# A change to a kernel

A Trainium2 kernel in Tile. Each change is traced through the code before it is run; then its result is given, and at the end why.

## The inputs

From the reference program:

~~~python
D_MODEL = 1024
BATCH = 1
SEQ = 1024
DEPTH = 1
N_HEADS_MLA = 8
QK_NOPE_DIM = 64
QK_ROPE_DIM = 32
V_HEAD_DIM = 64
Q_LORA_RANK = 384
KV_LORA_RANK = 256
D_MLA = N_HEADS_MLA * V_HEAD_DIM
N_CONV_GROUPS = 4
CONV_GROUP_DIM = 64
D_CONV = N_CONV_GROUPS * CONV_GROUP_DIM
CONV_WIDTH = 3
N_FOURIER_GROUPS = 4
FOURIER_GROUP_DIM = 64
D_FOURIER = N_FOURIER_GROUPS * FOURIER_GROUP_DIM
D_MIX = D_MLA + D_CONV + D_FOURIER
IN_SPLITS = (Q_LORA_RANK, KV_LORA_RANK, QK_ROPE_DIM, D_CONV, D_CONV, D_CONV, D_FOURIER)
D_IN = sum(IN_SPLITS)
N_EXPERT_GROUPS = 4
EXPERTS_PER_GROUP = 8
TOP_K_IN_GROUP = 2
D_EXPERT = 256
Q_BLOCK = 128
ROPE_THETA = 10000.0
LN_EPS = 1e-5
RMS_EPS = 1e-6
DEEPNORM_ALPHA = (2.0 * DEPTH) ** 0.25
DEEPNORM_BETA = (8.0 * DEPTH) ** -0.25
kernel_name = 'hybrid_mla_conv_fourier_hmoe_deepnorm_encoder'
_drawn_inputs = setup_inputs
def setup_inputs(seed: int = 0) -> dict:
    key = jax.random.key(seed)
    ks = jax.random.split(key, 24)
    f32 = jnp.float32
    L = DEPTH
    def nrm(k, shape, scale):
        return jax.random.normal(k, shape, f32) * scale
    return {
        'x': nrm(ks[0], (BATCH, SEQ, D_MODEL), 1.0),
        'ln_in_g': 1.0 + nrm(ks[1], (D_MODEL,), 0.02),
        'ln_in_b': nrm(ks[2], (D_MODEL,), 0.02),
        'w_in': nrm(ks[3], (L, D_MODEL, D_IN), D_MODEL ** -0.5),
        'g_q': 1.0 + nrm(ks[4], (L, Q_LORA_RANK), 0.02),
        'g_kv': 1.0 + nrm(ks[5], (L, KV_LORA_RANK), 0.02),
        'w_uq': nrm(ks[6], (L, Q_LORA_RANK, N_HEADS_MLA, QK_NOPE_DIM + QK_ROPE_DIM), Q_LORA_RANK ** -0.5),
        'w_ukv': nrm(ks[7], (L, KV_LORA_RANK, N_HEADS_MLA, QK_NOPE_DIM + V_HEAD_DIM), KV_LORA_RANK ** -0.5),
        'w_conv': nrm(ks[8], (L, CONV_WIDTH, D_CONV), CONV_WIDTH ** -0.5),
        'w_out': nrm(ks[9], (L, D_MIX, D_MODEL), DEEPNORM_BETA * D_MIX ** -0.5),
        'ln1_g': 1.0 + nrm(ks[10], (L, D_MODEL), 0.02),
        'ln1_b': nrm(ks[11], (L, D_MODEL), 0.02),
        'w_group': nrm(ks[12], (L, D_MODEL, N_EXPERT_GROUPS), D_MODEL ** -0.5),
        'b_group': nrm(ks[13], (L, N_EXPERT_GROUPS), 0.01),
        'w_router': nrm(ks[14], (L, D_MODEL, N_EXPERT_GROUPS, EXPERTS_PER_GROUP), D_MODEL ** -0.5),
        'b_router': nrm(ks[15], (L, N_EXPERT_GROUPS, EXPERTS_PER_GROUP), 0.01),
        'w_gate': nrm(ks[16], (L, N_EXPERT_GROUPS, EXPERTS_PER_GROUP, D_MODEL, D_EXPERT), D_MODEL ** -0.5),
        'w_up': nrm(ks[17], (L, N_EXPERT_GROUPS, EXPERTS_PER_GROUP, D_MODEL, D_EXPERT), D_MODEL ** -0.5),
        'w_down': nrm(ks[18], (L, N_EXPERT_GROUPS, EXPERTS_PER_GROUP, D_EXPERT, D_MODEL), DEEPNORM_BETA * D_EXPERT ** -0.5),
        'ln2_g': 1.0 + nrm(ks[19], (L, D_MODEL), 0.02),
        'ln2_b': nrm(ks[20], (L, D_MODEL), 0.02),
    }
def setup_inputs(seed=0):
    import zlib
    import numpy as np
    out = dict(_drawn_inputs(seed))
    spreads = {}
    factors = {'g_q': 8.0,
     'g_kv': 8.0,
     'b_group': 23.43,
     'b_router': 23.319,
     'ln2_g': 8.057,
     'ln2_b': 8.361}
    for name, (base, spread) in spreads.items():
        noise = np.random.default_rng([zlib.crc32(name.encode()), seed]).standard_normal(out[name].shape)
        drawn = base * np.exp(spread * noise) if base else spread * noise
        out[name] = jnp.asarray(drawn.astype(out[name].dtype))
    for name, factor in factors.items():
        out[name] = (out[name] * factor).astype(out[name].dtype)
    return out
~~~

## The kernel

This version passes the check below. Parts that the changes do not touch are left out, as marked.

~~~python
import numpy as np
from concourse import bass, mybir
F32 = mybir.dt.float32
F32R = mybir.dt.float32r
BF16 = mybir.dt.bfloat16
I32 = mybir.dt.int32
U32 = mybir.dt.uint32
AF = mybir.ActivationFunctionType
ALU = mybir.AluOpType
AX = mybir.AxisListType
PSUM = bass.MemoryType.PSUM
DRAM = bass.MemoryType.DRAM
P = 128
NTOK = 1024
D = 1024
NT = NTOK // P
KD = D // P
H = 8
QR = 384
KVR = 256
NE = 32
BLK = P
NOV = 15
EMPTY = 4096.0
ALPHA = 2.0 ** 0.25
SCALE = 96 ** -0.5
LN_EPS = 1e-5
RMS_EPS = 1e-6
# ... lines 29 to 35 stand in the diff
    c["ident"] = np.eye(P, dtype=np.float32)
    inv = (1.0 / (np.float32(10000.0) ** (np.arange(0, 32, 2, dtype=np.float32) / np.float32(32)))).astype(np.float32)
    ang = (np.arange(NTOK, dtype=np.float32)[:, None] * inv[None, :]).astype(np.float32).astype(np.float64)
    cos, sin = np.cos(ang).T, np.sin(ang).T
    c["ropec"] = np.ascontiguousarray(np.tile(np.concatenate([cos, cos], 0), (4, 1)).astype(np.float32))
    c["ropes"] = np.ascontiguousarray(np.tile(np.concatenate([-sin, sin], 0), (4, 1)).astype(np.float32))
    b = np.arange(NF).reshape(2, P)
    k2 = np.arange(NF)
    ft = np.zeros((RF, P, 2, 2, NF))
    for k1 in range(RF):
        for be in range(2):
# ... lines 47 to 50 left out
    c["ft"] = ft.astype(np.float32).reshape(RF, P, 4 * NF)
    i = np.arange(64)
    th = 2 * np.pi * ((i[:, None] * i[None, :]) % 64) / 64
    bd = np.zeros((P, 2, P))
    for g in range(2):
        s = slice(64 * g, 64 * g + 64)
        bd[s, 0, s] = np.cos(th) / 256
# ... lines 58 to 71 stand in the diff
    z = {"x": a["x"].reshape(NTOK, D)}
    w = a["w_in"][0]
    bc = 672
    order = [w[:, 384:512], w[:, 512:640], w[:, 0:128], w[:, 128:256], w[:, 256:384], w[:, 1440:1568], w[:, 1568:1696]]
    for j in range(2):
        for s in (1, 2, 0):
            lo = bc + 256 * s + 128 * j
# ... lines 79 to 89 left out
    def wqt(cols):
        return cols.reshape(3, P, P).transpose(1, 0, 2).reshape(P, 3 * P)
    qt = [wqt(wq[:, 2 * hp:2 * hp + 2, :64].reshape(QR, P)) for hp in range(4)]
    qt += [wqt(wq[:, 4 * j:4 * j + 4, 64:].reshape(QR, P)) for j in range(2)]
    z["wq"] = np.stack(qt)
# ... lines 95 to 101 stand in the diff
    z["br"] = np.concatenate([a["b_router"][0].reshape(-1), a["b_group"][0]])[None]
    gu = np.concatenate([a["w_gate"][0].reshape(NE, KD, P, 256), a["w_up"][0].reshape(NE, KD, P, 256)], -1)
    z["wgu"] = gu.transpose(0, 2, 1, 3).reshape(NE, P, KD * 512)
    z["wd"] = a["w_down"][0].reshape(NE, 2, P, D).transpose(0, 2, 1, 3).reshape(NE, P, 2 * D)
    z.update(constants())
    return {k: np.ascontiguousarray(v) for k, v in z.items()}
def build(tc, nc, A, dbg=None, stop=None):
    import contextlib
    V, S, G, T = nc.vector, nc.scalar, nc.gpsimd, nc.tensor
    ctx = contextlib.ExitStack()
    cp = ctx.enter_context(tc.tile_pool(name="cp", bufs=1))
    tp = ctx.enter_context(tc.tile_pool(name="tp", bufs=1))
    sp = ctx.enter_context(tc.tile_pool(name="sp", bufs=2))
    dp = ctx.enter_context(tc.tile_pool(name="dp", bufs=1, space=DRAM))
    pp = ctx.enter_context(tc.tile_pool(name="pp", bufs=1, space=PSUM))
    SLOTS = {"W": 7, "H": 16, "L": 10, "O": 8, "M": 6}
    def dump(name, ap):
        if dbg and name in dbg:
            nc.sync.dma_start(A[name], ap)
    def f32(ap):
        return ap.bitcast(F32)
    def big(tag, name, dt=F32, shape=(P, 1024)):
        return tp.tile(list(shape), dt, name=name, tag=tag, bufs=SLOTS[tag])
    def acc(name="acc"):
        return pp.tile([P, 1024], F32, name=name, tag="acc", bufs=3)
    def sm(name="sm"):
        return pp.tile([P, 512], F32, name=name, tag="sm", bufs=2)
    def s2(name, shape=(P, 512)):
        return sp.tile(list(shape), F32, name=name, tag="s2", bufs=4)
    def qtile(name, dt=F32):
        return sp.tile([P, 512], dt, name=name, bufs=1)
    def split(src, hi, lo):
        S.activation(hi, src, AF.Copy)
        V.tensor_sub(lo, src, f32(hi))
    def mm3(out, lh, ll, rh, rl, start, stop):
# ... lines 137 to 142 stand in the diff
        return slice(t * P, (t + 1) * P)
    ident = cp.tile([P, P], F32, name="ident")
    nc.scalar.dma_start(ident, A["ident"])
    vec = cp.tile([P, 43], F32, name="vec")
    nc.scalar.dma_start(vec, A["vec"])
# ... lines 148 to 150 left out
    eps = cp.tile([P, 2], F32, name="eps")
    V.memset(eps[:, 0:1], LN_EPS)
    V.memset(eps[:, 1:2], RMS_EPS)
    ones = cp.tile([P, P], F32, name="ones")
    V.memset(ones, 1.0)
# ... lines 156 to 161 stand in the diff
        st = sp.tile([P, 2, 6], F32, name="st", bufs=4)
        for j in range(2):
            V.bn_stats(st[:, j], src[:, half(j)])
        mv = sp.tile([P, 2], F32, name="mv", bufs=4)
        V.bn_aggr(mv, st)
        rs = sp.tile([P, 1], F32, name="rs", bufs=4)
        S.activation(rs, mv[:, 1:2], AF.Sqrt, bias=eps[:, 0:1])
# ... lines 169 to 174 left out
    def load_w(j):
        n = 512 if j == "pe" else 1024
        raw = big("W", "wr", F32, (P, n))
        nc.sync.dma_start(raw, A["wpe"] if j == "pe" else A["wt"][j])
        wts[j] = [raw, n]
    def split_w(j):
        raw, n = wts[j]
        wh, wl = big("W", "wh", F32R, (P, n)), big("W", "wl", F32R, (P, n))
# ... lines 183 to 205 left out
    def scaled_residual(t):
        al = big("M", "al")
# ... lines 208 to 211 left out
        ps = sm("tr")
# ... lines 213 to 215 left out
        S.activation(h, ps, AF.Identity, bias=lnb[:, k:k + 1], scale=lng[:, k:k + 1])
        V.tensor_copy(hh[k][:, half(hf_)], h)
        V.tensor_sub(hl[k][:, half(hf_)], h, f32(hh[k][:, half(hf_)]))
    IP = {}
    def inproj_half(j, i):
        wh, wl = wts[j]
# ... lines 222 to 244 left out
    for k in range(KD):
        transp(1, k)
    S.activation(ag, ag, AF.Copy, scale=ALPHA)
    S.activation(ab, ab, AF.Copy, scale=ALPHA)
    for t in range(NT):
        scaled_residual(t)
    inproj_half(5, 1)
    split_w(0)
    inproj_half(6, 1)
    load_w(1)
    oT = [None] * 8
    fu = []
    def fourier_in(ct, ps):
        fT = big("L", "fT")
        S.activation(fT, ps, AF.Copy)
        av = [big("L", "fa", F32, (P, 4, 256)) for _ in range(2)]
        for t in range(8):
            ps = sm("fc")
            T.matmul(ps[:, :256], fT[:, tok(t)], bd, start=True, stop=True)
            S.activation(av[t // 4][:, t % 4], ps[:, :256], AF.Copy)
        return av
    def butterfly(av):
# ... lines 267 to 278 left out
        G.tensor_tensor(us[1][:, :, 0:128], m_[:, :, 0:128], mm_[:, :, 128:256], ALU.subtract)
        G.tensor_tensor(us[1][:, :, 128:256], m_[:, :, 128:256], mm_[:, :, 0:128], ALU.add)
        G.tensor_tensor(us[3][:, :, 0:128], m_[:, :, 0:128], mm_[:, :, 128:256], ALU.add)
        G.tensor_tensor(us[3][:, :, 128:256], m_[:, :, 128:256], mm_[:, :, 0:128], ALU.subtract)
        fu.append(us)
    ft = {}
    def load_ft(k1):
        ft[k1] = big("W", "ftab", F32, (P, 2, 2, NF))
        nc.sync.dma_start(ft[k1].rearrange("p a b n -> p (a b n)"), A["ft"][k1])
    def fourier_out(k1, ct):
        if oT[6 + ct] is None:
            oT[6 + ct] = big("O", "oF")
        ov = oT[6 + ct].rearrange("p (k r) -> p r k", r=RF)
        ps = sm("fy")
        n = 0
        for be in range(2):
            for ri in range(2):
                T.matmul(ps[:, :NF], fu[ct][k1][:, be, 128 * ri:128 * ri + 128], ft[k1][:, be, ri], start=n == 0,
                         stop=n == 3)
                n += 1
        S.activation(ov[:, k1], ps[:, :NF], AF.Copy)
    fa0 = fourier_in(0, IP[5])
    inproj_half(0, 0)
    fa1 = fourier_in(1, IP[6])
    inproj_half(0, 1)
    split_w(1)
    load_w(2)
    class Latent:
# ... lines 307 to 317 left out
        def norm(self):
# ... lines 319 to 360 left out
    V.tensor_mul(kr, IP["pe"][0:32], ropek[0])
    V.tensor_mul(k2, IP["pe"][32:64], ropek[1])
    V.tensor_add(kr, kr, k2)
    S.activation(kr, kr, AF.Copy, scale=SCALE)
    krs = big("O", "krs")
    krh, krl = krs[0:32], krs[32:64]
    S.activation(krh.bitcast(F32R), kr, AF.Copy)
    V.tensor_sub(krl, kr, krh)
    split_w(7)
    load_w(8)
    cvs = {}
    inproj(7)
    cvs[0] = big("O", "cs")
    S.activation(cvs[0], IP[7], AF.Copy)
    cq = lq.done()
    split_w(8)
    load_w(9)
    def conv_mid(j, ps):
        up = big("O", "up")
        V.tensor_mul(up, ps, cvs[j])
        y = big("O", "oC")
        V.tensor_scalar(y, up, wconv[:, 3 * j + 1:3 * j + 2], None, op0=ALU.mult)
        V.scalar_tensor_tensor(y[:, 1:], up[:, :NTOK - 1], wconv[:, 3 * j:3 * j + 1], y[:, 1:], op0=ALU.mult, op1=ALU.add)
        V.scalar_tensor_tensor(y[:, :NTOK - 1], up[:, 1:], wconv[:, 3 * j + 2:3 * j + 3], y[:, :NTOK - 1],
                               op0=ALU.mult, op1=ALU.add)
        oT[4 + j] = y
    inproj(8)
    conv_mid(0, IP[8])
    split_w(9)
    load_w(10)
    inproj(9)
    V.tensor_mul(oT[4], IP[9], oT[4])
    split_w(10)
    load_w(11)
    inproj(10)
    cvs[1] = big("O", "cs")
    S.activation(cvs[1], IP[10], AF.Copy)
    split_w(11)
    load_w(12)
    inproj(11)
    conv_mid(1, IP[11])
    split_w(12)
    def load_kv(name, tag):
        raw = big("W", name + "r")
        nc.sync.dma_start(raw, A[name])
        rv = raw.rearrange("p (a k c) -> p a k c", k=2, c=P if name == "wk" else 512)
        for k in range(2):
            G.tensor_scalar(rv[:, :, k], rv[:, :, k], gkv[:, k:k + 1], 0.0, op0=ALU.mult, op1=ALU.add)
        h_, l_ = big(tag, name + "h", F32R), big(tag, name + "l", F32R)
        split(raw, h_, l_)
        return h_, l_
    wvh, wvl = load_kv("wv", "W")
    wkh, wkl = load_kv("wk", "M")
    inproj(12)
    V.tensor_mul(oT[5], IP[12], oT[5])
    for n, (ch, cl) in enumerate(ckv + cq):
        dump(f"cn{n}", f32(ch))
# ... lines 418 to 435 stand in the diff
        for k in range(3):
            G.tensor_scalar(raw[:, tok(k)], raw[:, tok(k)], gq[:, k:k + 1], 0.0, op0=ALU.mult, op1=ALU.add)
        wh, wl = qtile("wqh", F32R)[:, :3 * P], qtile("wql", F32R)[:, :3 * P]
        split(raw, wh, wl)
        return wh, wl
    def qproj(w):
        ps = acc("qp")
        for i in range(2):
            for k in range(3):
                mm3(ps[:, half(i)], w[0][:, tok(k)], w[1][:, tok(k)], cq[k][0][:, half(i)], cq[k][1][:, half(i)],
                    k == 0, k == 2)
        return ps
    def qnope(hp, ps):
        d = sets[hp % 2]
        S.activation(d["QE"][0:64], ps[0:64], AF.Copy)
        V.tensor_sub(d["QEl"][0:64], ps[0:64], f32(d["QE"][0:64]))
        S.activation(d["QO"][64:128], ps[64:128], AF.Copy)
        V.tensor_sub(d["QOl"][64:128], ps[64:128], f32(d["QO"][64:128]))
# ... lines 454 to 466 stand in the diff
        d = sets[hp % 2]
        rh, rl = pes[hp // 2]
        b = 64 * (hp % 2)
        S.activation(d["QE"][64:96], f32(rh[b:b + 32]), AF.Copy)
        V.tensor_copy(d["QEl"][64:96], f32(rl[b:b + 32]))
        if hp == 0:
            G.tensor_copy(d["QO"][0:32], rh[b + 32:b + 64])
        else:
            S.activation(d["QO"][0:32], f32(rh[b + 32:b + 64]), AF.Copy)
        V.tensor_copy(d["QOl"][0:32], f32(rl[b + 32:b + 64]))
    def kproj(hp):
        ps = acc("kp")
        for i in range(2):
            for k in range(2):
                ks = slice(hp * 256 + k * P, hp * 256 + (k + 1) * P)
# ... lines 482 to 497 left out
    def max_tile(h, t):
        q, _, k, _ = operands(h)
        r, z, m = rows(h)
        if t == 0:
            G.memset(f32(q[z]), 0.0)
            mxs[h] = sp.tile([P, NT], F32, name="mx")
        ps = acc("mp")
        for i in range(2):
            T.matmul(ps[:, half(i)], q[r, tok(t)], k[r, half(i)], start=True, stop=True)
        V.tensor_reduce(mxs[h][:, t:t + 1], ps, AX.X, ALU.max)
    def max_rows(h):
        q = operands(h)[0]
        m = rows(h)[2]
        ps = sm("mt")
        T.transpose(ps[0:NT, 0:P], mxs[h], ident)
        V.tensor_tensor(q[m].rearrange("r (t j) -> r t j", t=NT),
                        negi[:, :, None].to_broadcast([NT, NT, P]),
                        ps[0:NT, None, 0:P].to_broadcast([NT, NT, P]), ALU.mult)
    def vproj(t):
        ps = acc("vp")[:, 0:512] if t == 7 else sm("vp")
        for k in range(2):
            mm3(ps, ckv[k][0][:, tok(t)], ckv[k][1][:, tok(t)], wvh[:, half(k)], wvl[:, half(k)], k == 0, k == 1)
        S.activation(vv[t // 2][:, t % 2], ps, AF.Copy)
    pvs, prob, ssums = {}, {}, {}
    def score(h, t):
        q, ql, k, kl = operands(h)
        r = rows(h)[0]
        ps = acc("sc")
# ... lines 526 to 535 left out
    def pv(h, t):
        if t == 0:
            pvs[h] = sm("pv")
        p = prob.pop((h, t))
        for i in range(2):
            T.matmul(pvs[h][64 * i:64 * i + 64], vv[t // 2][:, t % 2, 64 * h:64 * h + 64], p[:, half(i)],
                     start=t == 0, stop=t == NT - 1)
    def finish(h):
        dn = sm("dn")
        for i in range(2):
            T.matmul(dn[64 * i:64 * i + 64], ones[:, 0:64], ssums[h][:, half(i)], start=True, stop=True)
        num, rec = s2("num"), s2("rec")
        S.activation(num, pvs[h], AF.Copy)
        S.activation(rec, dn, AF.Copy)
        for i in range(2):
            V.reciprocal(rec[:, 256 * i:256 * i + 256], rec[:, 256 * i:256 * i + 256])
        if h % 2 == 0:
            oT[h // 2] = big("O", "oM")
        o = oT[h // 2][64 * (h % 2):64 * (h % 2) + 64]
        for i in range(2):
            hs = slice(64 * i, 64 * i + 64)
            V.tensor_mul(o[:, half(i)], num[hs], rec[hs])
    w1 = qw(4)
    ropes["c"], ropes["s"] = big("O", "ropec"), big("O", "ropes")
    nc.sync.dma_start(ropes["c"], A["ropec"])
# ... lines 561 to 592 stand in the diff
        nc.sync.dma_start(wraw[m], A["wo"][m])
    def split_wo(m):
        woh[m], wol[m] = big("H", f"woh{m}", F32R), big("H", f"wol{m}", F32R)
        split(wraw[m], woh[m], wol[m])
    MAXES = [{0: (0,), 1: (1,), 2: (2,), 3: (3, 4), 4: (5,), 5: (6, 7)}, {3: (0, 1), 4: (2, 3), 5: (4, 5), 6: (6, 7)}]
# ... lines 598 to 612 stand in the diff
            us = MAXES[h % 2].get(t, ()) if nxt < H else ()
            for u in us[:1]:
                max_tile(nxt, u)
            if h % 2 == 1 and t < 2:
                pv(h - 1, 6 + t)
            if h > 0 and t == 2:
                finish(h - 1)
            if t >= 2:
                pv(h, t - 2)
            for u in us[1:]:
                max_tile(nxt, u)
            if nxt < H and t == 6 + h % 2:
                max_rows(nxt)
            if early and t == 4:
                wn = qw(nxt // 2 + 1)
            if early and t == 7:
                qnope(nxt // 2 + 1, qproj(wn))
# ... lines 630 to 658 stand in the diff
    brt = cp.tile([P, 36], F32, name="brt")
    nc.sync.dma_start(brt, A["br"].to_broadcast([P, 36]))
    wcs = cp.tile([P, 36], F32, name="wcs")
    lg = cp.tile([P, NT, 40], F32, name="lg")
    V.memset(lg[:, :, 36:40], -3.0e38)
# ... lines 664 to 672 stand in the diff
    OHf = OH.rearrange("p c t g e -> p c t (g e)")
    cpre = qtile("wqh")
    ltb, oneb = cpre[:, 0:64].bitcast(BF16), cpre[:, 64:128].bitcast(BF16)
    C, pre = (view(cpre[:, o:o + 128].bitcast(BF16), t=NT, e=NE) for o in (128, 256))
    V.tensor_copy(ltb, tri)
    V.tensor_copy(oneb, ones)
    wts_, ptok = (view(kept_w[:, 288 + 16 * j:304 + 16 * j], c=2, t=NT) for j in range(2))
    tabs, cw, cz = kept_w[:, 320:384], kept_w[:, 384:416], kept_w[:, 416:448]
# ... lines 681 to 685 left out
    class Scratch:
        def __init__(self, name, n=1024):
            self.t, self.n, self.c = (big("W", name) if n > 512 else s2(name)), 0, n
        def __call__(self, *shape):
            n = int(np.prod(shape))
            v = self.t[:, self.n:self.n + n]
            self.n += n
            assert self.n <= self.c, (self.n, shape)
            return v if len(shape) == 1 else view(v, **{f"a{i}": k for i, k in enumerate(shape)})
    def router_constants():
        ps = sm("rb")
        wb = view(s2("wb")[:, :KD * 36], k=KD, c=36)
        V.tensor_tensor(wb, wr, l1b[:, :, None].to_broadcast([P, KD, 36]), ALU.mult)
        V.tensor_tensor(wr, wr, l1g[:, :, None].to_broadcast([P, KD, 36]), ALU.mult)
        red = s2("red")
        for n, w in enumerate((wb, wr)):
            V.tensor_reduce(red[:, 36 * n:36 * n + 36], w.rearrange("p k c -> p c k"), AX.X, ALU.add)
        T.matmul(ps[:, 0:72], ones, red[:, 0:72], start=True, stop=True)
        V.tensor_add(brt, ps[:, 0:36], brt)
# ... lines 705 to 714 stand in the diff
        mm3(ps[:, half(i)], oh[t][:, m], ol[t][:, m], woh[m][:, half(i)], wol[m][:, half(i)], first, last)
    class Token:
        def __init__(self, t):
            self.t = t
        def half(self, i):
            x = al[self.t]
            if i == 0:
                self.st = sp.tile([P, 2, 6], F32, name="st", bufs=4)
            V.tensor_add(x[:, half(i)], self.ps[i][:, half(i)], x[:, half(i)])
            V.bn_stats(self.st[:, i], x[:, half(i)])
        def norm(self):
# ... lines 726 to 741 left out
            dump(f"h1{t}", h1)
        def transpose(self, qs=(0, 1)):
            if qs[0] == 0:
                self.xT = big("W", "xT", F32, (P, KD, P))
            for q in qs:
                ps = sm("xtr")
# ... lines 748 to 756 stand in the diff
            s = self.s = Scratch("rt", 512)
            gi, ei = s(8).bitcast(U32), s(8).bitcast(U32)
            goh, es, ev, oh8, base = s(4), s(4, 8), s(8), s(2, 8), s(36)
            V.scalar_tensor_tensor(base, wcs, self.nb, brt, op0=ALU.mult, op1=ALU.add)
            V.scalar_tensor_tensor(lg[:, t, 0:36], ps, self.rs, base, op0=ALU.mult, op1=ALU.add)
            gl, el = lg[:, t, 32:40], view(lg[:, t, 0:32], g=4, e=8)
# ... lines 763 to 776 left out
        def place(self):
            t, s = self.t, self.s
            ps = sm("pos")[:, :NE]
            T.matmul(ps, ltb, C[:, t], start=True, stop=t == 0)
# ... lines 781 to 796 stand in the diff
                V.tensor_tensor(tabs, ps, tabs, ALU.add)
            else:
                self.last = V.scalar_tensor_tensor(idx.rearrange("p j e -> p (j e)"), ps, EMPTY, tabs, op0=ALU.add, op1=ALU.add)
    def keep_scale(out, ix):
        V.tensor_tensor(out, ix[:, 1], ix[:, 0], ALU.subtract)
        V.tensor_scalar(out, out, -ALPHA / NTOK, ALPHA, op0=ALU.mult, op1=ALU.add)
    def combine_weights():
        s = Scratch("cw", 512)
        ex, gs, m1 = s(NT, 5), s(NT), s(NT)
        V.tensor_tensor(ex[:, :, 0:4], lg[:, :, 32:36], bc(top[:, 0, :, 0:1], NT, 4), ALU.subtract)
        V.tensor_tensor(ex[:, :, 4], top[:, 1, :, 1], top[:, 1, :, 0], ALU.subtract)
        S.activation(ex, ex, AF.Exp)
        V.tensor_reduce(gs, ex[:, :, 0:4], AX.X, ALU.add)
        V.tensor_scalar(m1, ex[:, :, 4], 1.0, None, op0=ALU.add)
# ... lines 811 to 852 stand in the diff
    hooks = {}
    for t in range(NT):
        d = max(part[t, i][-1] for i in range(2))
        for i in range(2):
            hooks.setdefault(part[t, i][-1] if t == NT - 1 else d, []).append((Token.half, t, i))
        hooks.setdefault(d, []).append((Token.norm, t))
# ... lines 859 to 881 stand in the diff
        tk[NT - 1].table()
    dump("lg", lg)
    if stop == "1C":
        ctx.close()
        return
    def overflow_counts():
        s, s3 = Scratch("ro"), Scratch("rx")
        q7, cnt = s(NE, 7), s(NE)
        ps = sm("cnt")
# ... lines 891 to 912 left out
        V.tensor_tensor(qq, bc(ptok[:, :, :, None], 2, NT, 7), bc(m128[:, None, None, :], 2, NT, 7), ALU.is_ge)
        V.tensor_reduce(qd, qq, AX.X, ALU.add)
        V.scalar_tensor_tensor(ptok, qd, -float(P), ptok, op0=ALU.mult, op1=ALU.add)
        V.tensor_tensor(obt, obt, qd, ALU.add)
        V.tensor_scalar(qd, qd, 0.5, None, op0=ALU.is_gt)
        V.tensor_tensor(obt, obt, qd, ALU.mult)
# ... lines 919 to 929 stand in the diff
        half_, tab = kept((3, NOV), "otmp"), kept((3, NOV), "otab")
        for c in range(2):
            ps = sm("tab")[:, :3 * NOV]
            for t in range(NT):
                T.matmul(ps, so[:, t], tv[:, c, t].rearrange("p j e -> p (j e)"), start=t == 0, stop=t == NT - 1)
            if c == 0:
                V.tensor_copy(half_.rearrange("p j e -> p (j e)"), ps)
                so = Scratch("os")(8, P)
# ... lines 938 to 949 left out
    wcount = [0]
    def wtile(name):
        n = wcount[0]
# ... lines 953 to 966 stand in the diff
        return lambda n, s: A[n][bass.ds(e, 1), :, s].rearrange("o p c -> p (o c)")
    def gather(b, g, idx):
        G.indirect_dma_start(out=g, out_offset=None, in_=h1_d, in_offset=bass.IndirectOffsetOnAxis(ap=idx, axis=0),
                             bounds_check=NTOK - 1, oob_is_err=False)
    ES = {}
    def split_e(b, j):
# ... lines 973 to 975 left out
        wh, wl = (big("W" if j == 4 else "O", n, F32R) for n in ("eh", "el"))
        S.activation(wh, EW[b][j], AF.Copy)
        (G if j in POOLLO else V).tensor_tensor(wl, EW[b][j], f32(wh), ALU.subtract)
        ES[b, j] = wh, wl
    def xtrans(b, g):
        xh, xl = big("W", "xe", F32R), big("W", "xe", F32R)
        for q in range(2):
# ... lines 983 to 991 stand in the diff
        ps = acc("gu")
        for k in range(KD):
            emm(ps[:, 0:512], xe[b], ES[b, k // 2], tok(k), half(k % 2), k == 0, k == KD - 1)
        return ps
    def hidden(ps, w):
        sh = s2("sh")
# ... lines 998 to 1002 left out
        ps = sm("htr")
# ... lines 1004 to 1009 left out
    def down(b, g, z, idx):
        hT = HT.pop(b)
        ps = acc("dn")
# ... lines 1013 to 1015 left out
        y = big("M", "ye")
        V.scalar_tensor_tensor(y, g, z, ps, op0=ALU.mult, op1=ALU.add)
        return G.indirect_dma_start(out=y_d, out_offset=bass.IndirectOffsetOnAxis(ap=idx, axis=0), in_=y, in_offset=None,
                                    bounds_check=2 * NTOK - 1, oob_is_err=False)
    def column(t, b):
        return t[:, b:b + 1]
# ... lines 1022 to 1038 stand in the diff
            if b < NS:
                ps = gate_up(b)
            if b > 0:
                split_e(b - 1, 4)
# ... lines 1043 to 1047 left out
            if b > 0:
                st = down(b - 1, gx[(b - 1) % GA], stat[b - 1][3], stat[b - 1][1])
# ... lines 1050 to 1094 left out
        V.scalar_tensor_tensor(r, y0, 1.0, y1, op0=ALU.mult, op1=ALU.add, accum_out=sc[:, 0:1])
        V.tensor_scalar(sc[:, 1:2], sc[:, 0:1], -1.0 / D, None, op0=ALU.mult)
        junk = acc("junk")
        S.activation(junk, r, AF.Square, bias=sc[:, 1:2], accum_out=sc[:, 2:3])
# ... lines 1099 to 1118 left out
~~~

## The check

Each version is built for the chip and then run in the instruction-level simulator with its race detector on. The run must end, and the outputs must be finite and agree with the reference within bounds. A version can fail by a data race, a semaphore race, a deadlock, NaN or inf, wrong values, a read of memory that it has not written, or a refusal by the build. The simulator fills memory that was never written with NaN and refuses most reads of bytes that still belong to an earlier tile. Tile gives a tile its slot at its first write; tiles of one tag take their slots in the order in which the code first writes them, while other ready work may be reordered; a deadlock over slots is found when the kernel is built.

## Change 1, to the kernel above

~~~diff
--- before.py
+++ after.py
@@ -29,7 +29,7 @@
 RF = 4
 NF = NTOK // RF
 LEAD = 4
-HOLD = 2
+HOLD = 0
 GA = 6
 def constants():
     c = {}
@@ -58,14 +58,15 @@
         bd[s, 1, s] = np.sin(th) / 256
     c["bd"] = bd.astype(np.float32).reshape(P, 2 * P)
     c["negi"] = -np.eye(NT, dtype=np.float32)
-    io = np.zeros((P, 310), np.float32)
+    io = np.zeros((P, 214), np.float32)
     io[:, 0:128] = np.arange(P)[None]
-    io[:, 128:256] = (np.arange(P)[:, None] < np.arange(P)[None])
-    t = np.arange(P)[:, None] + P * np.arange(NT)[None] - EMPTY
-    io[:, 256:288] = np.concatenate([t, t, t, t + NTOK], 1)
-    io[:, 288:295] = 128 * np.arange(1, 8)[None]
-    io[:, 295:310] = np.arange(1, 1 + NOV)[None]
+    t = P * np.arange(NT)[None] - EMPTY + np.zeros((P, 1))
+    io[:, 128:160] = np.concatenate([t, t, t, t + NTOK], 1)
+    io[:, 160:192] = np.arange(P)[:, None]
+    io[:, 192:199] = 128 * np.arange(1, 8)[None]
+    io[:, 199:214] = np.arange(1, 1 + NOV)[None]
     c["io"] = io
+    c["tri"] = (np.arange(P)[:, None] < np.arange(P)[None]).astype(np.float32)
     return c
 def layout(i):
     a = {k: np.asarray(v) for k, v in i.items()}
@@ -95,7 +96,8 @@
     wkv = a["w_ukv"][0]
     z["wk"] = wkv[:, :, :64].reshape(2, P, 4, P).transpose(1, 2, 0, 3).reshape(P, 1024)
     z["wv"] = wkv[:, :, 64:].reshape(2, P, 512).transpose(1, 0, 2).reshape(P, 1024)
-    z["wo"] = a["w_out"][0].reshape(KD, P, D)
+    z["wo"] = a["w_out"][0][:512].reshape(4, P, D)
+    z["woa"] = a["w_out"][0][512:].reshape(4, P, 4, 256).transpose(2, 1, 0, 3).reshape(4, P, 1024)
     z["rows"] = np.stack([a["ln_in_g"], a["ln_in_b"], a["ln1_g"][0], a["ln1_b"][0], a["ln2_g"][0], a["ln2_b"][0]])
     wr = np.concatenate([a["w_router"][0].reshape(D, NE), a["w_group"][0]], 1)
     z["wr"] = wr.reshape(KD, P, 36).transpose(1, 0, 2).reshape(P, KD * 36)
@@ -137,6 +139,9 @@
         T.matmul(out, lh, rh, start=start, stop=False)
         T.matmul(out, lh, rl, start=False, stop=False)
         T.matmul(out, ll, rh, start=False, stop=stop)
+    def view(v, **ns):
+        ks = " ".join(ns)
+        return v.rearrange(f"p ({ks}) -> p {ks}", **dict(list(ns.items())[1:]))
     def half(i):
         return slice(512 * i, 512 * i + 512)
     def tok(t):
@@ -156,6 +161,7 @@
     bd = big("L", "bd", F32, (P, 2 * P))
     negi = cp.tile([NT, NT], F32, name="negi")
     ah_d = dp.tile([NTOK, D], F32, name="ah_d")
+    pa_d = dp.tile([NTOK, D], F32, name="pa_d")
     h1_d = dp.tile([NTOK, D], F32, name="h1_d")
     y_d = dp.tile([2 * NTOK, D], F32, name="y_d")
     def stats(src):
@@ -418,18 +424,18 @@
     dump("kr", krh)
     dE = {n: big("H", n, F32R) for n in ("QE", "QEl", "KE", "KEl")}
     sets = []
-    for s in range(2):
-        d = {n: big("H", f"{n}{s}", F32R) for n in ("QO", "QOl", "KO", "KOl")}
+    def new_set():
+        d = {n: big("H", f"{n}{len(sets)}", F32R) for n in ("QO", "QOl", "KO", "KOl")}
         d.update(dE)
         sets.append(d)
+    new_set()
     vv = [big("H", "v", F32, (P, 2, 512)) for _ in range(4)]
-    def const_rows(d, e, zero, one, pe, eng=None):
-        eng = eng or G
+    def const_rows(d, e, zero, one, pe, kh, kl):
         for n in ("K" + e, "K" + e + "l", "Q" + e + "l"):
-            eng.memset(f32(d[n][zero]), 0.0)
-        eng.memset(f32(d["K" + e][one]), 1.0)
-        V.tensor_copy(d["K" + e][pe], krh)
-        V.tensor_copy(d["K" + e + "l"][pe], krl)
+            G.memset(f32(d[n][zero]), 0.0)
+        G.memset(f32(d["K" + e][one]), 1.0)
+        V.tensor_copy(d["K" + e][pe], kh)
+        V.tensor_copy(d["K" + e + "l"][pe], kl)
     def qw(j):
         raw = qtile("wqr")[:, :3 * P]
         nc.sync.dma_start(raw, A["wq"][j])
@@ -454,13 +460,13 @@
     pes = []
     swap = [(i + 16) % 32 for i in range(32)]
     ropes = {}
-    def qpe(ps, tag="M"):
+    def qpe(ps):
         r1, r2 = big("W", "r1"), big("W", "r2")
         V.tensor_mul(r1, ps, ropes["c"])
         V.stream_shuffle(r2, ps, swap)
         V.tensor_mul(r2, r2, ropes["s"])
         G.tensor_tensor(r1, r1, r2, ALU.add)
-        rh, rl = big(tag, "rh", F32R), big(tag, "rl", F32R)
+        rh, rl = big("M", "rh", F32R), big("M", "rl", F32R)
         split(r1, rh, rl)
         pes.append((rh, rl))
     def place_pe(hp):
@@ -561,32 +567,74 @@
     nc.sync.dma_start(ropes["s"], A["ropes"])
     order = contextlib.ExitStack()
     order.enter_context(tc.manual_schedule(engines={mybir.EngineType.PE}))
-    qpe(qproj(w1), "O")
+    qpe(qproj(w1))
     w0 = qw(0)
-    const_rows(sets[0], "E", slice(96, 128), slice(96, 104), slice(64, 96))
+    const_rows(sets[0], "E", slice(96, 128), slice(96, 104), slice(64, 96), krh, krl)
     knope(0, kproj(0))
     for t in range(2):
         vproj(t)
     qnope(0, qproj(w0))
-    const_rows(sets[0], "O", slice(32, 64), slice(32, 40), slice(0, 32))
-    place_pe(0)
+    const_rows(sets[0], "O", slice(32, 64), slice(32, 40), slice(0, 32), krh, krl)
     w2 = qw(5)
     load_ft(0)
     load_ft(1)
-    for t in range(2, 6):
+    for t in range(2, 5):
+        vproj(t)
+    qpe(qproj(w2))
+    for t in range(5, 8):
         vproj(t)
     for k1 in range(RF):
         if k1 >= 2:
             load_ft(k1)
         for ct in range(2):
-            max_tile(0, 2 * k1 + ct)
             fourier_out(k1, ct)
-    const_rows(sets[1], "O", slice(32, 64), slice(32, 40), slice(0, 32))
-    warm = sp.tile([P, 1], F32, name="warm", bufs=1)
-    S.activation(warm, eps[:, 0:1], AF.Exp)
-    vproj(6)
-    max_rows(0)
-    vproj(7)
+    place_pe(0)
+    oh4, ol4 = [big("O", "oh4", F32R) for _ in range(4)], []
+    for m in range(4):
+        S.activation(oh4[m], oT[4 + m], AF.Copy)
+        lo = oT[4 + m].bitcast(F32R)
+        V.tensor_sub(lo, oT[4 + m], f32(oh4[m]))
+        ol4.append(lo)
+    quads = {}
+    def chunk(d, c, g):
+        return d.rearrange("(t p) n -> p t n", p=P)[:, 4 * g:4 * g + 4, 256 * c:256 * c + 256]
+    def load_quad(c, g):
+        quads[c, g] = big("W", "aq", F32, (P, 4, 256))
+        nc.sync.dma_start(quads[c, g], chunk(ah_d, c, g))
+    def load_woa(c):
+        raw = big("W", "woar")
+        nc.sync.dma_start(raw, A["woa"][c])
+        wh, wl = big("H", "woah", F32R), big("H", "woal", F32R)
+        split(raw, wh, wl)
+        return view(wh, m=4, n=256), view(wl, m=4, n=256)
+    def early_pair(w, c, q):
+        ps = sm("ep")
+        for j in range(2):
+            for m in range(4):
+                ts = tok(2 * q + j)
+                mm3(ps[:, 256 * j:256 * j + 256], oh4[m][:, ts], ol4[m][:, ts], w[0][:, m], w[1][:, m], m == 0, m == 3)
+        x = quads[c, q // 2][:, 2 * (q % 2):2 * (q % 2) + 2]
+        V.tensor_add(x, ps.rearrange("p (j n) -> p j n", j=2), x)
+    wa = load_woa(0)
+    load_quad(0, 0)
+    for c in range(4):
+        wa_next = load_woa(c + 1) if c < 3 else None
+        for q in range(4):
+            n = 4 * c + q
+            if n < 15:
+                load_quad((n + 1) // 4, (n + 1) % 4 // 2) if n % 2 else None
+            early_pair(wa, c, q)
+            if q % 2:
+                nc.sync.dma_start(chunk(pa_d, c, q // 2), quads.pop((c, q // 2)))
+            if 2 <= n < 10:
+                max_tile(0, n - 2)
+            if n == 11:
+                warm = sp.tile([P, 1], F32, name="warm", bufs=1)
+                S.activation(warm, eps[:, 0:1], AF.Exp)
+                max_rows(0)
+        wa = wa_next
+    new_set()
+    const_rows(sets[1], "O", slice(32, 64), slice(32, 40), slice(0, 32), sets[0]["KO"][0:32], sets[0]["KOl"][0:32])
     woh, wol, wraw = [None] * KD, [None] * KD, [None] * KD
     def load_wo(m):
         wraw[m] = big("M", "wor")
@@ -598,15 +646,13 @@
     wn = None
     for h in range(H):
         if h == 6:
-            for m in range(6):
+            for m in range(4):
                 load_wo(m)
         nxt = h + 1
         odd = h % 2 == 1 and nxt < H
         early = h % 2 == 0 and nxt < H - 1
         for t in range(NT):
             score(h, t)
-            if h == 0 and t == 2:
-                qpe(qproj(w2))
             if odd and t == 0:
                 knope(nxt // 2, kproj(nxt // 2))
                 place_pe(nxt // 2)
@@ -630,29 +676,23 @@
             if odd and t == 7:
                 pv(h, 6)
                 pv(h, 7)
-            if h == 6 and t in (3, 6):
-                split_wo(t // 3 - 1)
-            if h == 7 and t in (3, 6):
-                split_wo(t // 3 + 1)
-    pv(H - 1, 6)
-    pv(H - 1, 7)
-    finish(H - 1)
+            if h >= 6 and t in (3, 6):
+                split_wo(2 * (h - 6) + t // 3 - 1)
     order.close()
-    for k in range(8):
-        dump(f"oT{k}", oT[k])
     if stop == "1B":
         ctx.close()
         return
-    for m in (6, 7):
-        load_wo(m)
     g1, b1 = big("L", "g1"), big("L", "b1")
     nc.sync.dma_start(g1, A["rows"][2:3].to_broadcast([P, D]))
     nc.sync.dma_start(b1, A["rows"][3:4].to_broadcast([P, D]))
-    io = cp.tile([P, 310], F32, name="io")
+    io = cp.tile([P, 214], F32, name="io")
     nc.sync.dma_start(io, A["io"])
-    iorow, tri = io[:, 0:128], io[:, 128:256]
-    ids = io[:, 256:288].rearrange("p (j c t) -> p c j t", j=2, c=2)
-    m128, n16 = io[:, 288:295], io[:, 295:310]
+    tri = s2("tri", (P, P))
+    nc.sync.dma_start(tri, A["tri"])
+    iorow = io[:, 0:128]
+    ids = io[:, 128:192].rearrange("p (h j c t) -> p c h j t", h=2, j=2, c=2)
+    m128, n16 = io[:, 192:199], io[:, 199:214]
+    SO = big("W", "SO", BF16, (P, NT, 2, P))
     kept_w = qtile("wql")
     wr = kept_w[:, :KD * 36].rearrange("p (k c) -> p k c", k=KD)
     nc.sync.dma_start(kept_w[:, :KD * 36], A["wr"])
@@ -664,9 +704,6 @@
     oh, ol, al = {}, {}, {}
     def kept(shape, name, dt=F32):
         return cp.tile([P] + list(shape), dt, name=name)
-    def view(v, **ns):
-        ks = " ".join(ns)
-        return v.rearrange(f"p ({ks}) -> p {ks}", **dict(list(ns.items())[1:]))
     def bc(ap, *shape):
         return ap.to_broadcast([P] + list(shape))
     OH = view(qtile("wqr"), c=2, t=NT, g=4, e=8)
@@ -705,10 +742,12 @@
         V.tensor_copy(wcs, ps[:, 36:72])
     def load_al(t):
         al[t] = big("M", "al2")
-        nc.sync.dma_start(al[t], ah_d[tok(t)])
-    def split_o(t):
-        oh[t], ol[t] = big("W", "oh", F32R, (P, KD, P)), big("W", "ol", F32R, (P, KD, P))
-        for m in (4, 5, 6, 7, 0, 1, 2, 3):
+        nc.sync.dma_start(al[t], pa_d[tok(t)])
+    def split_o(t, ms):
+        if 0 in ms:
+            oo = big("W", "oo", F32R, (P, 2, 4, P))
+            oh[t], ol[t] = oo[:, 0], oo[:, 1]
+        for m in ms:
             S.activation(oh[t][:, m], oT[m][:, tok(t)], AF.Copy)
             V.tensor_sub(ol[t][:, m], oT[m][:, tok(t)], f32(oh[t][:, m]))
     def op_part(ps, t, m, i, first, last):
@@ -748,9 +787,11 @@
                 for k in range(4):
                     T.transpose(ps[:, tok(k)], al[self.t][:, tok(4 * q + k)], ident)
                 S.activation(self.xT[:, 4 * q:4 * q + 4], view(ps, k=4, c=P), AF.Copy)
-        def logits(self):
-            ps = self.lg = sm("lg")[:, :36]
-            for k in range(KD):
+        def logits(self, qs=(0, 1)):
+            if qs[0] == 0:
+                self.lg = sm("lg")[:, :36]
+            ps = self.lg
+            for k in range(4 * qs[0], 4 * qs[-1] + 4):
                 T.matmul(ps, self.xT[:, k], wr[:, k], start=k == 0, stop=k == KD - 1)
         def choose(self):
             t, ps = self.t, self.lg
@@ -781,16 +822,19 @@
             if t > 0:
                 T.matmul(ps, oneb, pre[:, t - 1], start=False, stop=True)
             s.n = 0
-            pos, self.tv, self.so = s(2, NE), s(2, 2, NE), s(2, P)
+            pos, self.so = s(2, NE), SO[:, t]
+            self.tv = view(s(128).bitcast(BF16), c=2, h=2, j=2, e=NE)
             V.tensor_tensor(pos, bc(ps[:, None], 2, NE), OHf[:, :, t], ALU.mult)
             V.tensor_reduce(ptok[:, :, t], pos, AX.X, ALU.add)
-            V.tensor_tensor(self.tv, bc(OHf[:, :, None, t], 2, 2, NE), bc(ids[:, :, :, t, None], 2, 2, NE), ALU.mult)
+            V.tensor_tensor(self.tv.rearrange("p c h j e -> p c (h j) e"), bc(OHf[:, :, None, t], 2, 4, NE),
+                            bc(ids.rearrange("p c h j t -> p c (h j) t")[:, :, :, t, None], 2, 4, NE), ALU.mult)
             for c in range(2):
                 V.tensor_scalar(self.so[:, c], iorow, ptok[:, c, t:t + 1], None, op0=ALU.is_equal)
         def table(self):
             ps = sm("tab")[:, :2 * NE]
-            for c in range(2):
-                T.matmul(ps, self.so[:, c], self.tv[:, c].rearrange("p j e -> p (j e)"), start=c == 0, stop=c == 1)
+            for n in range(4):
+                c, h = n // 2, n % 2
+                T.matmul(ps, self.so[:, c], self.tv[:, c, h].rearrange("p j e -> p (j e)"), start=n == 0, stop=n == 3)
             if self.t == 0:
                 V.tensor_copy(tabs, ps)
             elif self.t < NT - 1:
@@ -811,42 +855,41 @@
         V.tensor_tensor(m1, m1, gs, ALU.mult)
         V.reciprocal(wts_[:, 0], m1)
         V.tensor_tensor(wts_[:, 1], wts_[:, 0], ex[:, :, 4], ALU.mult)
-        tv = view(s2("tv"), c=2, t=NT, e=NE)
-        V.tensor_tensor(tv, OHf, bc(wts_[:, :, :, None], 2, NT, NE), ALU.mult)
-        slot_sum(Scratch("cs")(8, P), ptok, lambda c, t: tv[:, c, t], NE, cw)
+        parts, rest = s(3, 2 * NT), s(2 * NT)
+        pb = view(s(3 * NT).bitcast(BF16), k=3, n=2 * NT)
+        w = wts_.rearrange("p c t -> p (c t)")
+        for k in range(3):
+            V.tensor_copy(pb[:, k], w if k == 0 else rest)
+            V.tensor_copy(parts[:, k], pb[:, k])
+            if k < 2:
+                V.tensor_tensor(rest, w if k == 0 else rest, parts[:, k], ALU.subtract)
+        tv = [view(s2("tv").bitcast(BF16), t=NT, k=4, e=NE) for c in range(2)]
+        ps = sm("tab")[:, :3 * NE]
+        for c in range(2):
+            for k in range(3):
+                V.tensor_tensor(tv[c][:, :, k], OHf[:, c], bc(parts[:, k, c * NT:(c + 1) * NT][:, :, None], NT, NE),
+                                ALU.mult)
+            for t in range(NT):
+                T.matmul(ps, SO[:, t, c], tv[c][:, t, 0:3].rearrange("p k e -> p (k e)"), start=c + t == 0, stop=c + t == NT)
+        V.tensor_reduce(cw, ps.rearrange("p (k e) -> p e k", k=3), AX.X, ALU.add)
         keep_scale(cz, idx)
     def slot_rows(so, key, c):
         for t in range(NT):
             V.tensor_scalar(so[:, t], iorow, key[:, c, t:t + 1], None, op0=ALU.is_equal)
-    def slot_mm(ps, so, val, c):
-        for t in range(NT):
-            T.matmul(ps, so[:, t], val(c, t), start=c + t == 0, stop=c + t == NT)
-    def slot_sum(so, key, val, n, out):
-        ps = sm("tab")[:, :n]
-        for c in range(2):
-            slot_rows(so, key, c)
-            slot_mm(ps, so, val, c)
-        V.tensor_copy(out, ps)
     STAGES = [[(Token.transpose, 2), (Token.logits, 6), (Token.choose, 6), (Token.place, 11), (Token.table, 14)],
               [(Token.transpose, 2), (Token.logits, 5), (Token.choose, 5)]]
     tk = {t: Token(t) for t in range(NT)}
-    load_al(0)
-    split_wo(4)
-    split_o(0)
     router_constants()
-    split_wo(5)
-    split_o(1)
-    split_wo(6)
-    split_wo(7)
-    seq = [(t, m, i) for t in (0, 1) for m in (0, 1, 2) for i in range(2)]
-    seq += [(t, m, i) for t in (0, 1) for i in range(2) for m in (4, 5, 6, 7, 3)]
-    for t in range(2, NT - 2):
-        seq += [(t, m, i) for i in range(2) for m in range(KD)]
-    for st in range(KD):
+    FT = 3
+    seq = [(t, m, i) for t in range(FT) for m in range(3) for i in range(2)]
+    seq += [(t, 3, i) for t in range(FT) for i in range(2)]
+    for t in range(FT, NT - 2):
+        seq += [(t, m, i) for i in range(2) for m in range(4)]
+    for st in range(4):
         seq += [(NT - 2, st, i) for i in range(2)]
         if st >= LEAD:
             seq += [(NT - 1, st - LEAD, i) for i in range(2)]
-    seq += [(NT - 1, m, i) for i in range(2) for m in range(KD - LEAD, KD)]
+    seq += [(NT - 1, m, i) for i in range(2) for m in range(4 - LEAD, 4)]
     part = {}
     for n, (t, m, i) in enumerate(seq):
         part.setdefault((t, i), []).append(n)
@@ -859,23 +902,35 @@
         if t < NT - 1:
             for f, o in STAGES[t == NT - 2]:
                 hooks.setdefault(d + o, []).append((f, t))
-    load_al(1)
+    TAIL = {1: lambda: pv(H - 1, 6), 3: lambda: pv(H - 1, 7), 9: lambda: finish(H - 1)}
+    for t in range(3):
+        load_al(t)
+    for t in range(FT):
+        split_o(t, (0, 1, 2))
     with tc.manual_schedule(engines={mybir.EngineType.PE}):
         for n, (t, m, i) in enumerate(seq):
             if n == min(part[t, i][0] for i in range(2)):
                 ps = acc("op")
                 tk[t].ps = [ps, acc("op") if t == NT - 1 else ps]
-                if t + 2 < NT:
-                    load_al(t + 2)
-                    split_o(t + 2)
+                if t >= FT - 1 and t + 1 < NT:
+                    split_o(t + 1, (0, 1, 2, 3))
+            if n in TAIL:
+                TAIL[n]()
+                if n == 9:
+                    for u in range(FT):
+                        split_o(u, (3,))
             op_part(tk[t].ps[i], t, m, i, n == part[t, i][0], n == part[t, i][-1])
             if n == len(seq) - 3:
                 tk[NT - 1].transpose((0,))
+            if n == len(seq) - 1:
+                tk[NT - 1].logits((0,))
             for f, k, *a in hooks.get(n, ()):
                 f(tk[k], *a)
+                if f is Token.norm and k + 3 < NT:
+                    load_al(k + 3)
         tk[NT - 1].transpose((1,))
         tk[NT - 2].place()
-        tk[NT - 1].logits()
+        tk[NT - 1].logits((1,))
         tk[NT - 2].table()
         tk[NT - 1].choose()
         tk[NT - 1].place()
@@ -919,11 +974,12 @@
         return obt
     def overflow_table(obt):
         so, s = Scratch("os")(8, P), Scratch("oz")
-        bo, tv = s(2, NT, NOV), s(2, NT, 3, NOV)
+        bo, tv, gid = s(2, NT, NOV), s(2, NT, 3, NOV), s(2, 2, NT)
+        V.tensor_tensor(gid, ids[:, :, 0], ids[:, :, 1], ALU.add)
         V.tensor_tensor(bo, bc(n16[:, None, None, :], 2, NT, NOV), bc(obt[:, :, :, None], 2, NT, NOV), ALU.is_equal)
         for c in range(2):
             V.tensor_tensor(tv[:, c, :, 0:2], bc(bo[:, c, :, None, :], NT, 2, NOV),
-                            bc(ids[:, c].rearrange("p j t -> p t j")[:, :, :, None], NT, 2, NOV), ALU.mult)
+                            bc(gid[:, c].rearrange("p j t -> p t j")[:, :, :, None], NT, 2, NOV), ALU.mult)
         V.tensor_tensor(tv[:, :, :, 2], bo, bc(wts_[:, :, :, None], 2, NT, NOV), ALU.mult)
         slot_rows(so, ptok, 0)
         yield
@@ -953,14 +1009,13 @@
         wcount[0] += 1
         return big(WTAGS[n % len(WTAGS)], name)
     EW, xe, scat = {}, {}, []
-    def load_e(b, src, hold=6):
+    def load_e(b, src, js=range(6)):
         EW[b] = [wtile("we") for _ in range(6)]
-        fetch(b, src, hold)
-    def fetch(b, src, hold=6):
-        for j in range(6):
+        fetch(b, src, js)
+    def fetch(b, src, js=range(6), eng=nc.sync):
+        for j in js:
             n, o = ("wgu", 1024 * j) if j < 4 else ("wd", 1024 * (j - 4))
-            with tc.issue_after(tk[NT - 1].stored.ins) if j >= hold else contextlib.nullcontext():
-                nc.sync.dma_start(EW[b][j], src(n, slice(o, o + 1024)))
+            eng.dma_start(EW[b][j], src(n, slice(o, o + 1024)))
     def static_src(e):
         return lambda n, s: A[n][e][:, s]
     def dynamic_src(e):
@@ -983,9 +1038,10 @@
             ps = sm("xtr")
             for k in range(4):
                 T.transpose(ps[:, tok(k)], g[:, tok(4 * q + k)], ident)
-            S.activation(xh[:, half(q)], ps, AF.Copy)
+            cps = S.activation(xh[:, half(q)], ps, AF.Copy)
             V.tensor_sub(xl[:, half(q)], ps, f32(xh[:, half(q)]))
         xe[b] = xh, xl
+        return cps
     def emm(out, x, w, ks, cs, start, stop):
         mm3(out, x[0][:, ks], x[1][:, ks], w[0][:, cs], w[1][:, cs], start, stop)
     def gate_up(b):
@@ -1022,17 +1078,20 @@
     NS = NE + 1
     stat = [(column(ig, b), column(isc, b), column(cw, b), column(cz, b)) for b in range(NE)]
     stat.append((idxo[:, 0, 0:1], idxo[:, 1, 0:1], column(cwo, 0), column(czo, 0)))
-    gx = [big("M" if i < 4 else "L", f"gx{i}") for i in range(GA)]
-    for i in range(GA):
-        S.activation(gx[i], eps[:, 0:1].to_broadcast([P, D]), AF.Copy, scale=0.0)
+    gx = []
     for b in range(NE):
-        load_e(b, static_src(b), HOLD if b == 3 else 6)
+        load_e(b, static_src(b), range(HOLD) if b == 3 else range(6))
+        if b == 1:
+            for i in range(GA):
+                gx.append(big("M" if i < 4 else "L", f"gx{i}"))
+                S.activation(gx[i], eps[:, 0:1].to_broadcast([P, D]), AF.Copy, scale=0.0)
     for b in range(GA):
         gather(b, gx[b], stat[b][0])
-    with tc.issue_after(tk[NT - 1].last.ins):
-        combine_weights()
     with tc.manual_schedule(engines={mybir.EngineType.PE}):
-        xtrans(0, gx[0])
+        with tc.issue_after(tk[NT - 1].last.ins):
+            combine_weights()
+        with tc.issue_after(xtrans(0, gx[0]).ins):
+            fetch(3, static_src(3), range(HOLD, 6), nc.scalar)
         for j in range(4):
             split_e(0, j)
         for b in range(NS + 1):
~~~

### Trace

1. The diff, hunk by hunk.
 - `HOLD` goes from 2 to 0.
 - The `io` table shrinks to 214 columns and splits token ids into block and partition parts; `tri` becomes its own array.
 - `wo` keeps 4 blocks; `woa` holds the rest by column chunk.
 - `view` moves up. A DRAM tile `pa_d` is added.
 - `new_set()` replaces the loop. `const_rows` takes its sources as arguments. `qpe` always uses tag M.
 - The PE prologue is reordered, and an early out-projection is added (tags O, W, H, PSUM `sm`).
 - Attention loses its tail; the tail moves into `TAIL`.
 - `SO` (tag W, BF16), `tri` (s2), `load_al` from `pa_d`, and a `split_o` by subset.
 - `logits` takes `qs`; `place`, `table`, `combine_weights` are recast in BF16.
 - `seq`, `FT`, the hooks and the overflow `gid` change.
 - `load_e`/`fetch` take `js` and `eng`; `xtrans` returns an instruction; the `gx` zeroing moves inside the load loop; expert 3's fetch moves after `xtrans(0, ...)`.

2. Are the split ids exact in BF16? Block parts are multiples of 128 between -4096 and -2176, so at most 32 units of 128. Partition parts are 0 to 127. Both fit 8 significant bits. `table` runs n = 0..3, with start at 0 and stop at 3, summing (c, h) into 64 columns, and `EMPTY` is added at the end as before. The `io` order is (h j c t): column 128 + 32h + 16j + 8c + t, which matches the concatenation `[t, t, t, t + NTOK]`. Exact.

3. Do the scratch views fit? `place` takes 64 + 128 = 192 of 512. `combine_weights` takes 40 + 8 + 8 + 48 + 16 + 24 = 144 of 512; its `pb` is 24 words, so 48 BF16 values = 3 × 16. Each `tv` is 8·4·32 = 1024 BF16 values in 512 words. The group starts at c+t = 0 and stops at c+t = 8, reached only by (1,7). `overflow_table` takes 240 + 720 + 32 = 992 of 1024 in the printed lines. All fit.

4. The early out-projection. `load_quad(0,0)` comes first; n = 1 loads (0,1), n = 3 loads (1,0), n = 13 loads (3,1), n = 15 loads none. `early_pair` at n = 7 is c = 1, q = 3, reads `quads[1,1]`, and the store pops it. Tokens `tok(2*q + j)` agree with slot 2(q%2)+j of group q//2. The two 256-column groups in one `sm` bank run one after the other. The Trainium skill's PSUM page says that a `first_mm` clears the bits and not the data, so the finished j = 0 columns survive. `woa` gives p, m, 256, matching `oT[4 + m]`. Values agree.

5. Slots there. O: `oT[4..7]` plus four `oh4` is 8 of 8, after `krs` and the two rope tiles have had their last reads; `lo` aliases `oT`. H: 4 `dE` + 4 in set 0 + 4 `v` + two `woah`/`woal` pairs = 16; pair 2 waits for pair 0, whose readers are all of c = 0. M: `wkh`, `wkl`, two `rh`/`rl` pairs = 6. In O and H each waiting tile waits only on earlier work.

6. `const_rows(sets[1], ...)` reads `sets[0]["KO"][0:32]`. Those bytes were written by set 0's own "O" call at `slice(0, 32)`. The printed writes to other rows go to 32:64; `knope` is left out.

7. The attention tail. `pv(7,6)` runs at n = 1, `pv(7,7)` at n = 3, `finish(7)` at n = 9. The first m = 3 entry is n = 18, and `split_o(u, (3,))` follows `finish` at n = 9. Tokens 0 to 2 hold the three `acc` slots; token 0 ends at n = 19 and token 3 first writes at n = 24. `load_al(k+3)` follows `norm(k)`, so tokens 3 to 7 are loaded before their `half`. `sm` sees pvs[7], `rb`, `dn` with two slots, and `rb` frees after its VectorE copies. No circle here.

8. Expert weights: who first writes each tile, and in what code order?
 `load_e(b, static_src(b), range(HOLD) if b == 3 else range(6))` runs for all b in `range(NE)`, 32 trips. Trips 0, 1, 2 write 18 tiles. Trip 3 calls `wtile` six times and fetches `range(0)`, so it writes none. Trips 4 to 31 write 168 more. Only afterwards, inside the manual section and after `xtrans(0, gx[0])`, does `fetch(3, static_src(3), range(HOLD, 6), nc.scalar)` write EW[3].
 A slot is given at the first write, in code order within a tag. EW[3] is therefore last in line behind EW[4] to EW[31] in each tag it uses.

9. Can those 168 tiles obtain slots before EW[3]? The list `WTAGS` is left out, but the whole of `SLOTS` sums to 7 + 16 + 10 + 8 + 6 = 47 slots, against 186 tiles ahead of EW[3]. Most of them must reuse slots freed by earlier experts, so experts well beyond 3 must have been consumed first.
 What consumes an expert is `split_e(b, j)`, which reads `EW[b][j]` and writes `eh`, `el` under tags O (8 slots) and W. The printed calls place `split_e(0, j)` first, then the loop in b. Those ES tiles are also first written in code order, and are freed by matmuls whose PE order is fixed by `manual_schedule`: expert 3 before expert 4.

10. Follow the schedule. EW[0], EW[1], EW[2] are consumed and freed; EW[4] and later experts take every freed slot. `split_e(3, 0)` needs `EW[3][0]`, unwritten. `split_e(4, 0)` writes ES tiles that come after expert 3's in the tag order, and expert 4's PE work also stands behind expert 3's. So EW[4] and later cannot be released, EW[31] cannot be written, and EW[3] stays behind them: a closed cycle.
 Could the other queue rescue it? `nc.scalar` changes the issuing engine, not the tag's order; the `issue_after` edge only adds a further order of issue behind `xtrans(0)`. In the old code EW[3] was written in its place in the loop, with `issue_after(tk[NT - 1].stored.ins)` merely delaying j ≥ 2; its turn preceded EW[4]. The moved fetch gives up that turn.

11. Weighing. The arithmetic, shapes and early projection close on printed lines. The moved first write of EW[3] closes a slot cycle on every schedule that keeps the stated tag order, and such a cycle is met while building, before any value is computed. The left-out list `WTAGS` leaves the exact tags open, though the 47-slot total does not depend on it. The forecast is a deadlock over slots.

Verdict before the run: it deadlocks (chance of passing: 24 in 100).

### Result

The version deadlocked.

~~~text
DeadlockException: Deadlock detected!
Tile we_4431 (needed by I-4437, InstDMACopy from kernel.py::1018) is waiting for a slot of tag 'L' of pool 'tp' (bufs=10); all of that tag's slots are held by gx4_4361, gx5_4363, we_4383, we_4384, we_4385, we_4386, we_4387, we_4388, we_4395, we_4396.
Tile we_4424 (needed by I-4430, InstDMACopy from kernel.py::1018) is waiting for a slot of tag 'H' of pool 'tp' (bufs=16); all of that tag's slots are held by we_4370, we_4397, we_4398, we_4399, we_4400, we_4407, we_4408, we_4409, we_4410, we_4411, we_4412, we_4419, we_4420, we_4421, we_4422, we_4423.
If the tiles on a line above must be live at the same time, raise bufs= for their tag or give some of them another tag.
  line 1174, in kernel: with tile.TileContext(nc, schedule_with_timeline_sim=True) as tc:
~~~

## Trying a fix

Steps 8 to 10 found it. By creation order `we_4431` is `EW[8][0]` and `we_4424` `EW[7][5]`; experts 4 to 7 fill tags L and H beside `gx4`, `gx5` and `EW[2][5]` (`we_4370`). `EW[3]` must be written before `EW[4]`, still behind `xtrans(0, gx[0])`.

~~~diff
--- before.py
+++ after.py
@@ -1080,5 +1080,5 @@
     stat.append((idxo[:, 0, 0:1], idxo[:, 1, 0:1], column(cwo, 0), column(czo, 0)))
     gx = []
-    for b in range(NE):
+    for b in range(4):
         load_e(b, static_src(b), range(HOLD) if b == 3 else range(6))
         if b == 1:
@@ -1093,4 +1093,6 @@
         with tc.issue_after(xtrans(0, gx[0]).ins):
             fetch(3, static_src(3), range(HOLD, 6), nc.scalar)
+        for b in range(4, NE):
+            load_e(b, static_src(b))
         for j in range(4):
             split_e(0, j)
~~~

Experts 4 to 31 are now first written after the late fetch of expert 3, so each tag hands out slots in the order of use. `wtile` is still called in expert order, so every tile keeps its tag. `xtrans(0, gx[0])` needs a gather and no later weight. The build stopped before any value was computed, so a race or wrong value in the left-out or rewritten parts could still show; the recount of those parts found none. Chance of passing: 83 in 100.

The patched version was refused by the build.

~~~text
DOES NOT COMPILE: [INTERNAL_ERROR] [NCC_INLA001] Unhandled exception with message: === BIR verification failed ===
Reason: Instruction output is consumed by FP32r matmult I-1657 but is not rounded to FP32r
Instruction: I-1100
Opcode: TensorScalarPtr
Instruction Source: (TensorScalarPtr: I-1100)Source Kernel "kernel:"File "kernel.py",line 388
Output index: 0
Argument AP:
Access Pattern: [[1024,128],[1,1024]]
Offset: 0
Memory Location: {oC_1099}@SB<0,143872>(128x4096)#Internal DebugInfo: <oC_1099||[128, 1024]>
[cut]
~~~

### A second try, on top of the first

The deadlock is gone; the build now reaches a fault it had hidden. `I-1100` writes `oC_1099`, a tile of `conv_mid`, as plain fp32, and FP32r matmul `I-1657` consumes that location. The report is cut, so later entries are unseen. The line of change 1 is `lo = oT[4 + m].bitcast(F32R)`: `lo` lies in the memory of `oT[4]` to `oT[7]`, whose earlier fp32 writes the verifier also judges, although `V.tensor_sub` overwrites them with FP32r. The fourier tiles have the same slip. The repair here gives each `lo` its own F32R tile. After split m, `oT[4 + m]` has no later reader, so eight O slots hold the tiles through m = 2. At m = 3 the live ones are `oT[7]`, four `oh4` and four `lo`, nine; the last `lo` therefore goes to W.

~~~diff
--- before.py
+++ after.py
@@ -593,5 +593,5 @@
     for m in range(4):
         S.activation(oh4[m], oT[4 + m], AF.Copy)
-        lo = oT[4 + m].bitcast(F32R)
+        lo = big("O" if m < 3 else "W", "ol4", F32R)
         V.tensor_sub(lo, oT[4 + m], f32(oh4[m]))
         ol4.append(lo)
~~~

Every `lo` now has `V.tensor_sub` with an F32R output as its only writer. O peaks at eight, each wait being for an earlier split. In W the last `lo` leaves six slots for the `woar` and `aq` tiles, of which about five are live at once, and it is freed after the last `early_pair`. A further refusal behind the cut, or a race or wrong value that no run has reached yet, is the remaining risk. Chance of passing: 76 in 100.

The patched version passed the check.

The run confirms both repairs together: the build completes and the outputs agree in the simulator, the patched version not having been run on a chip. The patch cures both faults. It keeps the late fetch of expert 3 and gives up the in-place `lo` and the early place of the loads for experts 4 to 31. The first try named only a race or a wrong value as what could still show, and its recount missed `lo = oT[4 + m].bitcast(F32R)`, which the build refuses. The second repair changes no value: in the refused version too, `V.tensor_sub` wrote the whole of `lo` as F32R before a matmul read it, so that repair only meets the rule of the build. The slot orders that both tries count on rest in part on left-out lines, such as the list `WTAGS`; only the run bears them out. No other printed place shows either slip.

## Why change 1 failed

The deadlock follows from one rule of the check: a slot is given at a tile's first write, and tiles of one tag are first written in code order. `load_e(3, ...)` with `HOLD = 0` creates six tiles and writes none, so in each tag it uses the later `fetch(3, ...)` queues behind the other experts' tiles of the loop. Before the change all six copies were issued inside trip 3. The `hold` argument only delayed four of them behind `tk[NT - 1].stored`, and their turn stayed ahead of expert 4's.

The second fault has another rule, stated by the build for an instruction like `I-1100`, a `V.tensor_scalar`: if an FP32r matmul consumes its output, it must round it to FP32r. The verifier applied it to the tile's memory, so a `bitcast` of a tile written earlier as fp32 by an instruction like `I-1100` does not meet it, even when a rounding write covers the bytes afterwards. Before the change `split_o` put both halves of every `oT` block into tiles created as F32R, and no matmul read `oT` itself.

On a chip. The build stops while the instructions are being ordered, so no program exists and nothing reaches a chip.

The trace in hindsight. The forecast of a deadlock over slots was right. Steps 8 to 10 decided it: the write of `EW[3]` placed after those of `EW[4]` to `EW[31]`.

Step 10 has one false statement: "EW[0], EW[1], EW[2] are consumed and freed". The message still lists `we_4370`, the last tile of expert 2, among the H holders, so the cycle closes before expert 2 is wholly released. The sums in step 9 hold: 47 slots in all, 18 + 168 = 186 tiles ahead.

The trace missed the second fault. Step 5 notes that "`lo` aliases `oT`" and counts it only as a saved slot, and step 11 says that the early projection closes. The values did agree, but the build refused those tiles as FP32r operands once the deadlock was gone.

To carry over. When a load is moved later than a loop that writes other tiles of the same tags, check that its tile's first write does not fall behind tiles whose release depends on it, be it through data, a fixed engine order or the order of a tag. When a tile's memory is reused through a `bitcast` as an FP32r matmul operand, check every earlier writer of that tile, not only the last one.
